# A change to a kernel

A Trainium2 kernel in raw Bass. Each change is traced through the code before it is run; then its result is given, and at the end why.

## The inputs

From the reference program:

~~~python
D_MODEL = 1024
BATCH = 1
SEQ = 1024
DEPTH = 1
CHUNK = 64
RNN_WIDTH = 1024
RNN_HEADS = 8
RNN_HEAD_DIM = RNN_WIDTH // RNN_HEADS
CONV_WIDTH = 4
LRU_C = 8.0
SGU_WIDTH = 1024
SGU_GROUPS = 8
SGU_GROUP_DIM = SGU_WIDTH // SGU_GROUPS
SGU_BLOCK = 2 * CHUNK
D_FF = 3 * D_MODEL
FFN_CONV_WIDTH = 3
N_BRANCHES = 2
N_MOD = 6
EPS = 1e-6
IN_COLS = 2 * RNN_WIDTH + 2 * SGU_WIDTH + N_BRANCHES * D_MODEL
kernel_name = "hybrid_rglru_sgu_convffn_block"
_drawn_inputs = setup_inputs
def setup_inputs(seed: int = 0) -> dict:
    key = jax.random.key(seed)
    ks = jax.random.split(key, 26)
    def nrm(k, shape, scale):
        return jax.random.normal(k, shape, jnp.float32) * scale
    a_c = jax.random.uniform(ks[12], (DEPTH, RNN_WIDTH), jnp.float32, 0.9, 0.999)
    s = a_c ** (1.0 / LRU_C)
    lru_lambda = jnp.log(s) - jnp.log1p(-s)
    return {
        "x": nrm(ks[0], (BATCH, SEQ, D_MODEL), 1.0),
        "c": nrm(ks[1], (BATCH, D_MODEL), 1.0),
        "w_ada": nrm(ks[2], (DEPTH, D_MODEL, N_MOD * D_MODEL), D_MODEL ** -0.5),
        "b_ada": nrm(ks[3], (DEPTH, N_MOD * D_MODEL), 0.02),
        "norm_mix_g": 1.0 + nrm(ks[4], (DEPTH, D_MODEL), 0.05),
        "w_in": nrm(ks[5], (DEPTH, D_MODEL, IN_COLS), D_MODEL ** -0.5),
        "rnn_conv_w": nrm(ks[6], (DEPTH, CONV_WIDTH, RNN_WIDTH), CONV_WIDTH ** -0.5),
        "rnn_conv_b": nrm(ks[7], (DEPTH, RNN_WIDTH), 0.02),
        "lru_w_a": nrm(ks[8], (DEPTH, RNN_HEADS, RNN_HEAD_DIM, RNN_HEAD_DIM), RNN_HEAD_DIM ** -0.5),
        "lru_b_a": nrm(ks[9], (DEPTH, RNN_WIDTH), 0.02),
        "lru_w_x": nrm(ks[10], (DEPTH, RNN_HEADS, RNN_HEAD_DIM, RNN_HEAD_DIM), RNN_HEAD_DIM ** -0.5),
        "lru_b_x": nrm(ks[11], (DEPTH, RNN_WIDTH), 0.02),
        "lru_lambda": lru_lambda,
        "sgu_ln_g": 1.0 + nrm(ks[13], (DEPTH, SGU_WIDTH), 0.05),
        "sgu_ln_b": nrm(ks[14], (DEPTH, SGU_WIDTH), 0.02),
        "sgu_w_s": nrm(ks[15], (DEPTH, SGU_GROUPS, SGU_BLOCK, SGU_BLOCK), SGU_BLOCK ** -0.5),
        "sgu_b_s": 1.0 + nrm(ks[16], (DEPTH, SGU_GROUPS, SGU_BLOCK), 0.1),
        "w_branch_a": nrm(ks[17], (DEPTH, RNN_WIDTH, D_MODEL), RNN_WIDTH ** -0.5),
        "w_branch_b": nrm(ks[18], (DEPTH, SGU_WIDTH, D_MODEL), SGU_WIDTH ** -0.5),
        "w_out": nrm(ks[19], (DEPTH, D_MODEL, D_MODEL), D_MODEL ** -0.5),
        "norm_ffn_g": 1.0 + nrm(ks[20], (DEPTH, D_MODEL), 0.05),
        "w_up": nrm(ks[21], (DEPTH, D_MODEL, 2 * D_FF), D_MODEL ** -0.5),
        "ffn_conv_w": nrm(ks[22], (DEPTH, FFN_CONV_WIDTH, 2 * D_FF), FFN_CONV_WIDTH ** -0.5),
        "ffn_conv_b": nrm(ks[23], (DEPTH, 2 * D_FF), 0.02),
        "w_down": nrm(ks[24], (DEPTH, D_FF, D_MODEL), D_FF ** -0.5),
        "norm_final_g": 1.0 + nrm(ks[25], (D_MODEL,), 0.05),
    }
def setup_inputs(seed=0):
    import zlib
    import numpy as np
    out = dict(_drawn_inputs(seed))
    spreads = {}
    factors = {'lru_b_a': 38.301,
     'lru_b_x': 8.0,
     'sgu_ln_g': 6.996,
     'sgu_ln_b': 28.588,
     'ffn_conv_b': 6.072,
     'rnn_conv_b': 3.577,
     'sgu_b_s': 3.564,
     'norm_ffn_g': 2.725}
    for name, (base, spread) in spreads.items():
        noise = np.random.default_rng([zlib.crc32(name.encode()), seed]).standard_normal(out[name].shape)
        drawn = base * np.exp(spread * noise) if base else spread * noise
        out[name] = __import__('jax').numpy.asarray(drawn.astype(out[name].dtype))
    for name, factor in factors.items():
        out[name] = (out[name] * factor).astype(out[name].dtype)
    return out
~~~

## The kernel

This version passes the check below. Parts that the changes do not touch are left out, as marked.

~~~python
from contextlib import ExitStack
import concourse.bass as bass
from concourse import mybir
F32 = mybir.dt.float32
F32R = mybir.dt.float32r
ALU = mybir.AluOpType
ACT = mybir.ActivationFunctionType
AX = mybir.AxisListType.X
P = 128
HALF = 512
EPS = 1e-6
LRU_C = 8.0
def build(nc, a, out):
    _, S, D = a["x"].shape
    KT = D // P
    NB = S // P
# ... lines 17 to 20 left out
    CW = a["rnn_conv_w"].shape[1]
# ... lines 22 to 31 left out
    for t, rows in enumerate(ROWS):
        at = 0
# ... lines 34 to 48 left out
    w_pa, w_pb, w_o = (tiles_of(x) for x in ("w_branch_a", "w_branch_b", "w_out"))
# ... lines 50 to 54 left out
    with ExitStack() as ctx:
        def sem(name):
            return ctx.enter_context(nc.semaphore(name))
        BASE = (nc.sbuf_base + 31) // 32 * 32
        KB = 1024
        TILE = 4 * S
        OFF = {}
        at = BASE
# ... lines 63 to 68 left out
        def place(name, shape, dt, region, offset=0):
            return nc.alloc_sbuf_tensor_at(name, [P] + shape, dt, offset=OFF[region] + offset)
        QUAD = 8 * HALF * 4
        KH = KT // 2
# ... lines 73 to 108 left out
        tg = [place(f"tg{i}", [S], F32, "T", (1 + i) * TILE) for i in range(2)]
# ... lines 110 to 115 left out
        ya_raw = [place("ya_raw0", [KH, S], F32, "H", 3 * QUAD), place("ya_raw1", [KH, S], F32, "Y")]
        yb_split = [place(f"yb_split{k}", [2, S], F32R, "Y", ((1 + k // 2) % 4) * QUAD + k % 2 * 2 * TILE) for k in range(KT)]
        merged_split = place("merged_split", [KT, 2, S], F32R, "H")
# ... lines 119 to 126 stand in the diff
                    [place(f"ada_ring{2 + i}", [D], F32, "H", 3 * QUAD + i * TILE) for i in range(2)]]
        ada_acc = [place("ada_acc0", [D], F32, "X", 7 * TILE), place("ada_acc1", [D], F32, "H", 3 * QUAD + 2 * TILE)]
        n22, n12 = (place(n, [KH, HALF], F32, "H", (i + 1) * QUAD) for i, n in enumerate(("n22", "n12")))
# ... lines 130 to 147 left out
        qf = place("qf", [S], F32, "H", QUAD)
        sqf = [place(f"sqf{i}", [HALF], F32, "H", QUAD + TILE + i * 4 * HALF) for i in range(4)]
        fin = place("fin", [KT, S], F32, "Y")
        otok = place("otok", [NB, D], F32, "Y", 8 * TILE)
# ... lines 152 to 172 left out
        rs = const("rs", [KT])
# ... lines 174 to 185 left out
        XSLOT = (1, 2, 3)
# ... lines 187 to 189 left out
        ps = [ctx.enter_context(nc.psum_tensor(f"ps{i}", [P, 2, HALF], F32)) for i in range(4)]
        def flat(t):
            return t[:, :, :].rearrange("p h t -> p (h t)")
# ... lines 193 to 201 left out
        rbc_kept, acc_ready, row_sum, row_ready, cols_ready, s1_ready, shift_ready = (
            sem(x) for x in ("rbc_kept", "acc_ready", "row_sum", "row_ready", "cols_ready", "s1_ready", "shift_ready"))
        tn_ready, norm_hi, norm_lo, spilled = sem("tn_ready"), sem("norm_hi"), sem("norm_lo"), sem("spilled")
        u_made, sum_hi, sum_lo = sem("u_made"), sem("sum_hi"), sem("sum_lo")
# ... lines 206 to 213 left out
        tg_ready, tg_spilled, tg_back = sem("tg_ready"), [sem(f"tg_spilled{i}") for i in range(2)], [sem(f"tg_back{i}") for i in range(2)]
# ... lines 215 to 220 left out
        yb_hi, yb_lo, ma_done, mb_done, mg_hi, mg_lo = (
            sem(x) for x in ("yb_hi", "yb_lo", "ma_done", "mb_done", "mg_hi", "mg_lo"))
        ring_landed, ring_used = [sem(f"ring_landed{s}") for s in range(2)], sem("ring_used")
# ... lines 224 to 228 left out
        ss_ready, ss_root, diag_ready, rbc_ready, nt_ready = (
            sem(x) for x in ("ss_ready", "ss_root", "diag_ready", "rbc_ready", "nt_ready"))
        dsh_ready, t_made = sem("dsh_ready"), sem("t_made")
# ... lines 232 to 236 left out
        tile_done, down_used, fin_ready, sqf_ready, qf_added = (
            sem(x) for x in ("tile_done", "down_used", "fin_ready", "sqf_ready", "qf_added"))
        o_psum, o_act, o_dve, stored = (sem(x) for x in ("o_psum", "o_act", "o_dve", "stored"))
        H = [slice(h * HALF, (h + 1) * HALF) for h in range(2)]
        HB = NB // 2
# ... lines 242 to 249 stand in the diff
        SEQ += [("M", 0)] + [("D", (KT // 2) * c + i) for c in range(len(CHUNKS)) for i in range(KT // 2)] + [("L", 0)]
        PLAIN = 2
        LATE = (PLAIN + 1, PLAIN + 3)
        ND = KT + KT * len(CHUNKS)
        assert CHUNKS[-1][1] == NP
        AT = {item: pos for pos, item in enumerate(SEQ)}
        BANKS = [(ps[2], ps[1]), (ps[0], ps[3])]
        V_BLOCK = {AT["G", 2 + b] if b < 6 else AT["ZU", b - 6]: b for b in range(NB)}
        ADA_AT = {AT["A", 1]: 0, AT["A", 2]: 1, AT["B", 0]: 2, AT["B", 1]: 3}
# ... lines 259 to 264 stand in the diff
            if item in (("U", 0), ("B", 3)):
                return ("A11", "A21", "A12", "A22")
# ... lines 267 to 271 left out
        first_op, n_ops, used_at, slot_of, loads, s_slots, block_unit = {}, 0, {}, [], {}, {}, {}
# ... lines 273 to 303 left out
        NB3, N3 = first_op["B", 3], first_op["O", 3]
# ... lines 305 to 321 left out
        def prev_unit(pos, kind, back=1):
            return SEQ[pos - back][1] if pos >= back and SEQ[pos - back][0] == kind else None
        def outputs_read(pos, tile):
# ... lines 325 to 333 left out
            if kind == "M":
                return down_used, KT - 1 + tile
# ... lines 336 to 344 stand in the diff
        gate_keep = nc.dram_tensor("gate_keep", (P, 2 * KT, S), F32, kind="Internal").ap()
        block = ctx.enter_context(nc.Block())
        @block.sync
        def _(sp):
# ... lines 349 to 360 left out
            def weights(pos, start=0, stop=4):
                kind, u = item = SEQ[pos]
                for name, slot, freed_by in loads[item][start:stop]:
                    if freed_by is not None:
                        sp.wait_ge(f_lo, freed_by + 1)
                    if kind in "ML":
                        i = int(name[1])
                        src = w_down[:, 2 * NP + (2 if kind == "L" else 0) + i % 2, i // 2 * HALF:(i // 2 + 1) * HALF]
                        dst = raw[slot][:, :, :].rearrange("p k c -> p (k c)")
                    elif kind == "D":
                        (k0, k1), m = CHUNKS[u // (KT // 2)], 2 * (u % (KT // 2)) + int(name[1]) - 1
                        src = w_down.rearrange("p (k t) c -> p t k c", t=2)[:, int(name[2]) - 1, k0:k1, m * P:(m + 1) * P]
                        dst = raw[slot][:, 0:k1 - k0, :]
                    else:
# ... lines 375 to 381 stand in the diff
            def load_block_diag(m):
                if m:
# ... lines 384 to 386 left out
            def spill_gate(g, s):
                sp.wait_ge(tg_ready, 2 * g + s + 1)
                place_of = int((g, s) == (0, 1)) if g < 2 else s
                sp.dma_start(gate_keep[:, 2 * g + s, :], tg[place_of][:, :]).then_inc(tg_spilled[place_of], 16)
            def gate_back(i):
                for s in range(2):
                    if i == 0:
                        sp.wait_ge(yb_ready, KT)
# ... lines 395 to 401 stand in the diff
                    if k >= 2:
                        sp.wait_ge(ring_used, KT * e + k - 1)
                    elif e == 0:
                        sp.wait_ge(yb_lo, KT)
                    elif e == 2:
                        sp.wait_ge(*used_at[first_op["B", 0] - 1])
                    else:
                        sp.wait_ge(ring_used, KT * e)
# ... lines 410 to 428 left out
            for pos in range(2, NF):
# ... lines 430 to 463 left out
                if SEQ[now] == ("ZU", 1):
                    sp.wait_ge(mixed_ready, NB)
# ... lines 466 to 468 left out
                if SEQ[now] == ("ZU", 3):
                    sp.wait_ge(*used_at[first_op["ZU", 3]])
                    sp.dma_start(ya_raw[1][:, :, :], ya_keep[:, KH:KT, :]).then_inc(kept_back[1], 16)
# ... lines 472 to 480 stand in the diff
                kind, n = PLACE_OF[part]
                if PER_PAIR[kind] * j + n > 1:
                    sp.wait_ge(part_out[kind], 16 * (PER_PAIR[kind] * j + n - 1))
                src = (part_b[hid_slot(2 * j)], part_t[hid_slot(2 * j + 1)], part_3[hid_slot(2 * j)])[kind]
                sp.dma_start(hid_keep[:, BLOCK_ORDER.index(part), :, j, :], src[:, :, :].bitcast(F32)).then_inc(part_out[kind], 16)
# ... lines 486 to 536 left out
        def _(pool):
# ... lines 538 to 542 left out
            def weight_sums(item, parts=(0, 1)):
                n0, at = first_op[item], s_slots[item]
                made = 4 * block_unit[item]
                a11, a21, a22, a12, s1 = (raw[at[x][0]][:, 0:depth[n0], :] for x in ("A11", "A21", "A22", "A12", "S1"))
                if 0 in parts:
                    if at["S1"][1] is not None:
                        pool.wait_ge(f_lo, at["S1"][1] + 1)
                    pool.wait_ge(at["A21"][1], at["A21"][2])
                    pool.wait_ge(at["A22"][1], at["A22"][2])
                    nc.gpsimd.tensor_tensor(s1, a21, a22, ALU.add).then_inc(s_made, 1)
                    pool.wait_ge(at["A11"][1], at["A11"][2])
                    pool.wait_ge(s_made, made + 1)
                    nc.gpsimd.tensor_tensor(a21, a11, a21, ALU.subtract).then_inc(s_made, 1)
                if 1 in parts:
                    pool.wait_ge(f_lo, n0 + 1)
                    pool.wait_ge(s_made, made + 2)
                    nc.gpsimd.tensor_tensor(a11, s1, a11, ALU.subtract).then_inc(s_made, 1)
                    pool.wait_ge(f_lo, n0 + 2)
                    pool.wait_ge(at["A12"][1], at["A12"][2])
                    pool.wait_ge(s_made, made + 3)
                    nc.gpsimd.tensor_tensor(s1, a12, a11, ALU.subtract).then_inc(s_made, 1)
            for pos in range(2, AT["A", 0]):
# ... lines 565 to 569 left out
                if SEQ[pos] == ("ZV", 0):
# ... lines 571 to 597 stand in the diff
                    pool.wait_ge(sum_lo, IN_LO + O_PARTS + 4)
                    nc.gpsimd.tensor_copy(qf[:, H[h]], sqf[i % 4][:, :]).then_inc(qf_added, 1)
                else:
                    pool.wait_ge(qf_added, i)
                    nc.gpsimd.tensor_tensor(qf[:, H[h]], qf[:, H[h]], sqf[i % 4][:, :], ALU.add).then_inc(qf_added, 1)
        @block.tensor
        def _(pe):
            PRODUCTS = ((0, 0), (0, 1), (1, 0))
            def token_sums(psum, h, q=q):
                for j in range(HB):
                    last = nc.tensor.matmul(psum[:, j:j + 1], q[:, h * HALF + j * P:h * HALF + (j + 1) * P],
                                            ones[:, 0:1], start=True, stop=True)
                last.then_inc(ss_ready, 1)
# ... lines 611 to 642 left out
            COLS = ps[3][:, 1, :]
# ... lines 644 to 698 left out
            def three(bank, left, lk, right, rk, first, last, onto=False):
                for w, x in PRODUCTS:
                    done = nc.tensor.matmul(bank, left[:, w, lk, :], right[:, x, rk, :],
# ... lines 702 to 710 stand in the diff
            def unit(pos, t_base=None, between=None, chunk=None):
                act_t, val_t = BANKS[pos % 2]
# ... lines 713 to 715 left out
                def t_ready(i):
                    if t_base is not None:
                        pe.wait_ge(sum_lo, t_base + i)
# ... lines 719 to 886 left out
                        branch_tile(s, k)
# ... lines 888 to 919 stand in the diff
                for k in range(KT):
# ... lines 921 to 951 left out
            def first_unit():
# ... lines 953 to 968 left out
                right = (b12, b22)
                for k, s in turns:
                    if s == 0:
                        pe.wait_ge(norm_lo, 2 * KT + k + 1)
                    done = three(BANKS[0][s][:, 1, :], wop[(NU + 2 * (k // KH) + s) % 4], k % KH, right[k // KH], k % KH,
                                 k == 0, k == KT - 1)
# ... lines 975 to 980 stand in the diff
                bank = BANKS[pos % 2][m % 2]
                if m < 2:
                    set_free(pos, m)
                else:
                    pe.wait_ge(down_used, m - 1)
# ... lines 986 to 995 left out
            def last_down(i):
                h, m = divmod(i, KT)
                n0 = first_op["L", 0]
                if i < 4:
                    if i % 2 == 0:
                        set_free(len(SEQ) - 1, i // 2)
                else:
                    pe.wait_ge(down_used, ND + i - 3)
                for kk in range(2):
                    n = n0 + 2 * (m // 4) + kk
                    ready(n)
                    pe.wait_ge(hid_lo, kk + 3)
                    x_of = hid[hid_slot(2 * NP + 2 + kk)]
                    for w, x in PRODUCTS:
                        done = nc.tensor.matmul(quarter[i % 4], wop[n % 4][:, w, m % 4, :], x_of[:, x, H[h]],
                                                start=(kk == 0 and w == 0 and x == 0), stop=(kk == 1 and w == 1))
                done.then_inc(tile_done, 1)
            first_unit()
            for pos in range(NF + 1, len(SEQ) - 1):
# ... lines 1015 to 1018 left out
                elif kind == "D":
                    unit(pos, chunk=u // (KT // 2))
                elif u >= PLAIN:
# ... lines 1022 to 1059 stand in the diff
            def hi(n):
                slot, landed, count = slot_of[n]
                act.wait_ge(landed, count)
                if n >= 4:
                    act.wait_ge(*used_at[n - 4])
                nc.scalar.activation(wop[n % 4][:, 0, 0:depth[n], :], raw[slot][:, 0:depth[n], :], ACT.Copy).then_inc(f_hi, 1)
            def snap(pos, i):
                act_t, val_t = BANKS[pos % 2]
# ... lines 1068 to 1070 left out
                dst, src = ((p1, val_t[:, 0, :]), (p5, act_t[:, 1, :]), (u2, val_t[:, 0, :]))[i]
# ... lines 1072 to 1283 left out
            for pos in range(2, AT["A", 0]):
# ... lines 1285 to 1288 left out
                for w in range(7):
# ... lines 1290 to 1331 left out
                    if m is not None and w == 4:
                        gate_pair(m, BANKS[(pos - 1) % 2])
                        decay(m, hi, n0 + 8)
                    if m is not None and w == 6:
# ... lines 1336 to 1346 stand in the diff
                for w in range(4):
                    if SEQ[pos] == ("A", 0):
# ... lines 1349 to 1353 left out
                            yb_high(k)
                    if kind == "B" and i and w == 2:
# ... lines 1356 to 1375 stand in the diff
                    act.wait_ge(q2_added, m)
                nc.scalar.activation(sq_o[:, :], xT[:, m, :], ACT.Square).then_inc(sq2_ready, 1)
            for i in range(3):
# ... lines 1379 to 1394 stand in the diff
            hi(N3 + 3)
            proj_square(5)
            def square(m, h, read, added, done):
                act.wait_ge(read, added)
                nc.scalar.activation(sq[:, H[h]], xT[:, m, H[h]], ACT.Square).then_inc(done, 1)
            def token_root(h, psum, count):
                act.wait_ge(ss_ready, count)
                nc.scalar.activation(rs[:, HB * h:HB * h + HB], psum[:, 0:HB], ACT.Sqrt, bias=epsc, scale=1.0 / D)\
                    .then_inc(ss_root, 1)
# ... lines 1404 to 1505 left out
            for pos in range(NF + PLAIN, len(SEQ) - 1):
# ... lines 1507 to 1517 left out
                for w in range(7):
# ... lines 1519 to 1553 left out
                    if w == 6 and kind == "U":
                        tap(u, 0, pos)
                        if u == PLAIN:
# ... lines 1557 to 1562 stand in the diff
                if i >= 4:
                    act.wait_ge(qf_added, i - 3)
                nc.scalar.activation(sqf[i % 4][:, :], xT[:, m, H[h]], ACT.Square).then_inc(sqf_ready, 1)
                nc.scalar.activation(fin[:, m, H[h]], xT[:, m, H[h]], ACT.Identity, scale=C("norm_final_g", m))\
                    .then_inc(fin_ready, 1)
# ... lines 1568 to 1574 stand in the diff
                finish(i)
# ... lines 1576 to 1588 stand in the diff
        def _(dve):
# ... lines 1590 to 1595 left out
            def step(ins):
                dve.wait_ge(vch, step_number(ins))
            def lo(n):
                dve.wait_ge(f_hi, n + 1)
                kd = depth[n]
                V.tensor_tensor(wop[n % 4][:, 1, 0:kd, :], raw[slot_of[n][0]][:, 0:kd, :], wop[n % 4][:, 0, 0:kd, :].bitcast(F32),
                                ALU.subtract).then_inc(f_lo, 1)
            def join(pos, i):
                act_t, val_t = BANKS[pos % 2]
# ... lines 1605 to 1649 left out
            def mod_pieces(p, ks):
                acc, mine = part_acc[p], [k for k in range(KT) if k not in PE_ROWS[p]]
                for k in ks:
# ... lines 1653 to 1655 left out
                    else:
                        ins = V.scalar_tensor_tensor(acc[:, :], ada_w[p][:, k, :], cact[:, k:k + 1], acc[:, :], ALU.mult, ALU.add)
# ... lines 1658 to 1865 left out
            def ada_piece(e, k):
# ... lines 1867 to 1872 left out
                else:
                    dve.wait_ge(ring_used, KT * e + k)
                    V.scalar_tensor_tensor(acc[:, :], w[:, :], cact[:, k:k + 1], acc[:, :], ALU.mult, ALU.add)\
                     .then_inc(ring_used, 1)
                if k == KT - 1:
                    dve.wait_ge(ring_used, KT * e + KT)
                    dve.sem_inc(ada_sum, 1)
            def mod_part(e, bank):
# ... lines 1881 to 1905 stand in the diff
                gate = gate_a if kind == "A" else gate_b
                for w in range(4):
                    if SEQ[pos] == ("A", 0):
# ... lines 1909 to 1929 left out
                    if w == 2:
                        gate(2 * i)
# ... lines 1932 to 1966 stand in the diff
            def rms_diag(h):
                dve.wait_ge(ss_root, 1 + h)
                step(inverse_root(h))
# ... lines 1970 to 1992 left out
            def proj_half(s, h):
# ... lines 1994 to 1998 left out
                V.scalar_tensor_tensor(xT[:, m, H[h]], ps[s][:, h, :], g1h[:, m:m + 1], xT[:, m, H[h]],
                                       ALU.mult, ALU.add).then_inc(x2_ready if h else x2_half, 1)
            for i in range(3):
                pos = AT["O", i]
                n0 = first_op["O", i]
                for w in range(7):
                    if w >= 4:
# ... lines 2006 to 2022 stand in the diff
                        proj_evict(pos, 0)
            proj_evict(AT["O", 2], 1)
# ... lines 2025 to 2264 left out
                    if w == 6 and kind == "D":
                        evict(pos, 0)
# ... lines 2267 to 2272 stand in the diff
                dve.wait_ge(tile_done, KT + i + 1)
                V.scalar_tensor_tensor(xT[:, m, H[h]], quarter[i % 4], mod[:, 5 * KT + m:5 * KT + m + 1],
# ... lines 2275 to 2292 stand in the diff
            dve.wait_ge(diag_ready, 4)
            for i in range(HB, NB):
# ... lines 2295 to 2309 left out
~~~

## The check

Each version is built for the chip and then run in the instruction-level simulator with its race detector on. The run must end, and the outputs must be finite and agree with the reference within bounds. A version can fail by a data race, a semaphore race, a deadlock, NaN or inf, wrong values, a read of memory that it has not written, or a refusal by the build. The simulator fills memory that was never written with NaN and refuses most reads of bytes that still belong to an earlier tile. The race detector takes semaphore waits and drains, with what follows from them, as order. Queue order serves between TensorE's matmuls and transposes, except in the row-tile case below; on another engine it does not order a compute instruction's write after an earlier compute instruction's read, whatever the distance. It also counts as data races, when nothing orders them, two engines on one PSUM bank and 32-partition quadrant, reads included; two matmuls from different row tiles of one tiling mode into one bank and quadrant; and two Pool instructions in which different Q7 cores both read or both write the same 16 partitions, the cores being counted from each operand's start partition. A wait on an engine's compute instruction covers its earlier compute instructions. Most reads of SBUF or PSUM bytes last written under another tensor's name are refused, padding included.

## Change 1, to the kernel above

~~~diff
--- before.py
+++ after.py
@@ -119,8 +119,7 @@
         xT = place("xT", [KT, S], F32, "X")
         mt = place("mt", [S], F32, "T", 3 * TILE)
         to1q, to2q, to3q, to4q = (quad(f"to{i + 1}q", "Y", at * QUAD) for i, at in enumerate((1, 2, 3, 0)))
-        to1w, to3w, to4w = (place(f"to{i}w", [KH, HALF], F32, "Y", at * QUAD + QUAD // 2) for i, at in ((1, 2), (3, 3), (4, 0)))
-        to2w = xT[:, 0:KH, 0:HALF]
+        to2_last = place("to2_last", [HALF], F32, "T", 3 * TILE)
         snap_o1, snap_o5 = (place(n, [HALF], F32, "T", 2 * TILE + i * 4 * HALF) for i, n in enumerate(("snap_o1", "snap_o5")))
         sq_o = place("sq_o", [S], F32, "T", TILE)
         ada_ring = [[place("ada_ring0", [D], F32, "X", 6 * TILE), place("ada_ring1", [D], F32, "T", 3 * TILE)],
@@ -242,8 +241,9 @@
         SEQ = [("G", 0), ("G", 1)] + [("R", m) for m in range(KT)] + [("ZV", i) for i in range(4)]
         SEQ += [("G", g) for g in range(2, KT)] + [(kind, i) for kind in ("ZU", "A", "B", "O") for i in range(4)]
         NF = len(SEQ)
-        IN_SUMS, IN_HI, IN_LO = 4, 2 + 2 * KH, 4
-        O_SUMS, O_PARTS = 3, 7
+        IN_HI, IN_LO = 2 + 2 * KH, 4
+        O_SUMS, O_PARTS = 4 * KH, 8
+        O_ORDER = ("t1", "t2", "t1_last", "t2_last", "t3", "t3_last", "t4", "t4_last")
         SEQ += [("U", u) for u in range(FT)]
         NP = FT // 2 - 2
         CHUNKS = [(c, c + DK) for c in range(0, NP, DK)]
@@ -259,6 +259,8 @@
         SUMS_AT = {AT["A", 2]: 0, AT["A", 3]: 1, AT["B", 1]: 2, AT["B", 3]: 3}
         def plain(item):
             return item[0] in "ABML" or item in (("G", 0), ("O", 3)) or item[0] == "U" and item[1] < PLAIN
+        def row_of(t):
+            return t // 2 + KH * (t % 2)
         def left_of(item):
             if item[0] in "ML":
                 return [f"D{i}" for i in range(4)]
@@ -336,9 +338,9 @@
             if kind == "D":
                 return down_used, KT + 2 * u + tile + 1
             return taps_done, 2 * u + tile + 1
-        def branch_end(kind, m):
-            n0 = first_op[kind, m // 2]
-            return used_at[n0 + (2 + m % 2 if (kind, m // 2) == ("B", 3) else 2 * (m % 2) + 1)]
+        def branch_end(kind, t):
+            n0 = first_op[kind, t // 2]
+            return used_at[n0 + (2 + t % 2 if (kind, t // 2) == ("B", 3) else 2 * (t % 2) + 1)]
         x_keep = nc.dram_tensor("x_keep", (P, KT, S), F32, kind="Internal").ap()
         ya_keep = nc.dram_tensor("ya_keep", (P, KT, S), F32, kind="Internal").ap()
         hid_keep = nc.dram_tensor("hid_keep", (P, 7, 2, FT // 2, HALF), F32, kind="Internal").ap()
@@ -375,7 +377,7 @@
                         row, half = int(name[1]) - 1, int(name[2]) - 1
                         w, c0 = {"R": (w_in, row * D + u * P), "ZU": (w_in, 2 * D + (2 * u + row) * P),
                                  "ZV": (w_in, 3 * D + (2 * u + row) * P), "G": (w_in, 4 * D + (2 * (u if u > 1 else name[0] == "B") + row) * P),
-                                 "A": (w_pa, (2 * u + row) * P), "B": (w_pb, (2 * u + row) * P),
+                                 "A": (w_pa, (u + KH * row) * P), "B": (w_pb, (u + KH * row) * P),
                                  "O": (w_o, (2 * u + row) * P), "U": (w_up, (u + row * FT) * P)}[kind]
                         src, dst = w[:, KH * half:KH * half + KH, c0:c0 + P], raw[slot][:, :, :]
                     sp.dma_start(dst, src).then_inc(raw_land[slot], 16)
@@ -395,7 +397,7 @@
                         sp.wait_ge(tg_spilled[s], 16 * (7 if s else 9))
                     else:
                         sp.wait_ge(ma_done if i <= 4 else mb_done, 2 * (i - 1) % KT + s + 1)
-                    sp.dma_start(tg[s][:, :], gate_keep[:, 2 * i + s, :]).then_inc(tg_back[s], 16)
+                    sp.dma_start(tg[s][:, :], gate_keep[:, KT * (i // KH) + i % KH + KH * s, :]).then_inc(tg_back[s], 16)
             def ada_pieces(e, start, stop):
                 ring = ada_ring[e // 2]
                 for k in range(start, stop):
@@ -472,9 +474,8 @@
                 if SEQ[now] == ("O", 0):
                     sp.wait_ge(spilled, 16)
                     sp.wait_ge(mg_lo, KT)
-                    sp.wait_ge(u_made, IN_SUMS + 5)
-                    sp.wait_ge(sum_lo, IN_LO + 5)
-                    for i, ks in enumerate((slice(0, 2), slice(2, KH), slice(KH, KT))):
+                    for i, (ks, part) in enumerate(((slice(0, 2), "t3"), (slice(2, KH), "t3_last"), (slice(KH, KT), "t4_last"))):
+                        sp.wait_ge(sum_lo, IN_LO + O_ORDER.index(part) + 1)
                         sp.dma_start(xT[:, ks, :], x_keep[:, ks, :]).then_inc(x_landed[i], 16)
             def part_to_dram(j, part):
                 sp.wait_ge(*lo_made(j, part))
@@ -571,27 +572,12 @@
                     pool.wait_ge(ws_landed, 16)
                     nc.gpsimd.affine_select(out=ws_raw[:, :, :], in_=ws_raw[:, :, :], compare_op=ALU.is_ge, fill=0.0, base=0,
                                             pattern=[[0, G], [-1, P]], channel_multiplier=1).then_inc(ws_masked, 1)
-            def merged_sum(dst, left, right):
-                nc.gpsimd.tensor_tensor(dst, left, right, ALU.subtract).then_inc(u_made, 1)
-            weight_sums(("O", 0), (0,))
-            pool.wait_ge(*used_at[NB3 + 1])
-            pool.wait_ge(mb_done, KH)
-            merged_sum(to1w[:, 0:2, :], xT[:, 0:2, H[1]], xT[:, 0:2, H[0]])
-            merged_sum(to1w[:, 2:KH, :], xT[:, 2:KH, H[1]], xT[:, 2:KH, H[0]])
-            weight_sums(("O", 0), (1,))
-            pool.wait_ge(*used_at[NB3 + 3])
-            pool.wait_ge(mb_done, KT - 1)
-            merged_sum(to3w[:, 0:3, :], xT[:, KH:KT - 1, H[1]], xT[:, 0:3, H[1]])
-            pool.wait_ge(mb_done, KT)
-            merged_sum(to3w[:, 3:KH, :], xT[:, KT - 1:KT, H[1]], xT[:, 3:KH, H[1]])
-            pool.wait_ge(t_made, 3)
-            merged_sum(to4w[:, :, :], xT[:, KH:KT, H[0]], to2w)
-            weight_sums(("O", 1))
-            weight_sums(("O", 2))
+            for i in range(3):
+                weight_sums(("O", i))
             for pos in range(NF + PLAIN, len(SEQ) - 1):
                 if SEQ[pos][0] != "M":
                     weight_sums(SEQ[pos])
-            for i in range(2 * KT):
+            for i in range(2 * KT - 1):
                 h = i // KT
                 pool.wait_ge(sqf_ready, i + 1)
                 if i % KT == 0:
@@ -702,9 +688,11 @@
                                             start=(first and w == 0 and x == 0), stop=(last and w == 1),
                                             skip_group_check=onto)
                 return done
-            def product7(bank, n, right, onto=False):
+            def product7(bank, n, right, onto=False, row_ready=None):
                 ready(n)
                 for k in range(depth[n]):
+                    if row_ready is not None and k in row_ready:
+                        pe.wait_ge(*row_ready[k])
                     done = three(bank, wop[n % 4], k, right, k, not onto and k == 0, k == depth[n] - 1, onto)
                 done.then_inc(used, 1)
             UP_BLOCKS = (b11, t1q, t2q, b22, t3q, b21, t4q)
@@ -888,32 +876,30 @@
             last_branch(AT["B", 3])
             def merged_block(row, column):
                 return merged_split[:, row * KH:row * KH + KH, :, H[column]].rearrange("p k x t -> p x k t")
+            def part_ready(part):
+                return sum_lo, IN_LO + O_ORDER.index(part) + 1
             def proj_unit(pos):
                 act_t, val_t = BANKS[pos % 2]
                 i, n0, snaps = SEQ[pos][1], first_op[SEQ[pos]], 3 * block_unit[SEQ[pos]]
+                rows = [None] * 7
+                if i == 0:
+                    rows = [{0: (mg_lo, KT - 3), KH - 1: (mg_lo, KT - 1)}]
+                    rows += [{0: part_ready(t), KH - 1: part_ready(f"{t}_last")} for t in ("t1", "t2")]
+                    rows += [{0: (mg_lo, KT)}, {0: part_ready("t3"), KH - 1: part_ready("t3_last")}, None,
+                             {0: part_ready("t4_last")}]
                 set_free(pos, 1)
-                product7(val_t[:, 0, :], n0, merged_block(0, 0))
+                product7(val_t[:, 0, :], n0, merged_block(0, 0), False, rows[0])
                 set_free(pos, 0)
-                if i == 0:
-                    pe.wait_ge(sum_lo, IN_LO + 3)
-                product7(act_t[:, 1, :], n0 + 1, to1q)
+                product7(act_t[:, 1, :], n0 + 1, to1q, False, rows[1])
                 pe.wait_ge(snapped, snaps + 1)
-                if i == 0:
-                    pe.wait_ge(sum_lo, IN_LO + 5)
-                product7(val_t[:, 0, :], n0 + 2, to2q, True)
+                product7(val_t[:, 0, :], n0 + 2, to2q, True, rows[2])
                 pe.wait_ge(snapped, snaps + 2)
-                if i == 0:
-                    pe.wait_ge(mg_lo, KT)
-                product7(act_t[:, 1, :], n0 + 3, merged_block(1, 1), True)
+                product7(act_t[:, 1, :], n0 + 3, merged_block(1, 1), True, rows[3])
                 pe.wait_ge(snapped, snaps + 3)
-                if i == 0:
-                    pe.wait_ge(sum_lo, IN_LO + 6)
-                product7(val_t[:, 0, :], n0 + 4, to3q, True)
+                product7(val_t[:, 0, :], n0 + 4, to3q, True, rows[4])
                 product7(act_t[:, 0, :], n0 + 5, merged_block(1, 0))
                 pe.wait_ge(joined, snaps + 2)
-                if i == 0:
-                    pe.wait_ge(sum_lo, IN_LO + 7)
-                product7(val_t[:, 0, :], n0 + 6, to4q, True)
+                product7(val_t[:, 0, :], n0 + 6, to4q, True, rows[6])
             for i in range(3):
                 proj_unit(AT["O", i])
             def proj_half(s, h, middle=None, later=None):
@@ -975,6 +961,7 @@
                     if k in (KH - 1, KT - 1):
                         done.then_inc(used, 1)
             LB, OB = BANKS[(len(SEQ) - 1) % 2], BANKS[len(SEQ) % 2]
+            OUT_BANK = (OB[0], OB[1], LB[0], OB[0], OB[1], LB[0], LB[1], OB[0])
             quarter = [LB[0][:, 0, :], LB[0][:, 1, :], LB[1][:, 0, :], LB[1][:, 1, :]]
             def middle_down(m, pos):
                 n0 = first_op["M", 0]
@@ -1022,38 +1009,40 @@
                     unit(pos, t_base=IN_LO + O_PARTS if u == PLAIN else None)
                 else:
                     second_unit(pos)
-            def out_block(i, upto=KT, start=0):
-                psum = OB[i % 2]
-                if i >= 2 and start == 0:
-                    pe.wait_ge(o_act, i - 1)
-                    pe.wait_ge(o_dve, i - 1)
-                for m in range(start, upto):
-                    if i % HB == 0 or i % HB == 1:
+            def out_block(i):
+                psum = OUT_BANK[i]
+                if i == 0:
+                    pe.wait_ge(ss_root, 3)
+                elif i == 2:
+                    pe.wait_ge(down_used, ND + 2 * KT - 2)
+                elif i == 6:
+                    pe.wait_ge(ss_root, 4)
+                elif i > 2:
+                    freed = i - OUT_BANK[:i][::-1].index(psum)
+                    pe.wait_ge(o_act, freed)
+                    pe.wait_ge(o_dve, freed)
+                for m in range(KT):
+                    if i % HB == 0:
                         pe.wait_ge(fin_ready, KT * (i // HB) + m + 1)
                     last = nc.tensor.transpose(blocks(psum)[:, m, :], fin[:, m, i * P:(i + 1) * P], ident[:, :])
-                if upto == KT:
-                    last.then_inc(o_psum, 1)
+                last.then_inc(o_psum, 1)
             for i in range(KT + 4):
                 last_down(i)
             pe.wait_ge(qf_added, KT)
             pe.wait_ge(down_used, ND)
             token_sums(OB[0][:, 0, :], 0, qf)
             last_down(KT + 4)
-            pe.wait_ge(ss_root, 3)
             out_block(0)
             out_block(1)
-            last_down(KT + 5)
-            last_down(KT + 6)
+            for i in range(KT + 5, 2 * KT):
+                last_down(i)
             out_block(2)
             out_block(3)
-            last_down(KT + 7)
-            out_block(4)
             pe.wait_ge(down_used, ND + 2 * KT)
             pe.wait_ge(qf_added, 2 * KT)
-            token_sums(quarter[0], 1, qf)
-            out_block(5)
-            out_block(6)
-            out_block(7)
+            token_sums(LB[1][:, 0, :], 1, qf)
+            for i in range(HB, NB):
+                out_block(i)
         @block.scalar
         def _(act):
             epsc = eps_t[:, 0:1]
@@ -1336,11 +1325,13 @@
                         hi(n0 + 9)
                     if w == 6 and kind != "R":
                         OUT[kind](pos, 0)
-            def merged_high(k):
-                act.wait_ge(mb_done, k + 1)
-                if k >= 6:
+            def merged_high(t):
+                act.wait_ge(mb_done, t + 1)
+                if row_of(t) == KT - 2:
+                    act.wait_ge(ring_used, 4 * KT)
+                if row_of(t) == KT - 1:
                     act.wait_ge(mod_ready, 4)
-                nc.scalar.activation(merged_split[:, k, 0, :], xT[:, k, :], ACT.Copy).then_inc(mg_hi, 1)
+                nc.scalar.activation(merged_split[:, row_of(t), 0, :], xT[:, row_of(t), :], ACT.Copy).then_inc(mg_hi, 1)
             for pos in range(AT["A", 0], AT["B", 3]):
                 kind, i = SEQ[pos]
                 n0 = first_op[kind, i]
@@ -1356,20 +1347,29 @@
                         merged_high(2 * i - 2)
                         merged_high(2 * i - 1)
                     hi(n0 + w + 3)
-            def to_high(dst, src, sums, n):
-                act.wait_ge(sums, n)
-                nc.scalar.activation(dst, src, ACT.Copy).then_inc(sum_hi, 1)
+            to_of = {"t1": (to1q[:, :, 0:KH - 1, :], xT[:, 0:KH - 1, H[0]]), "t1_last": (to1q[:, :, KH - 1, :], xT[:, KH - 1, H[0]]),
+                     "t2": (to2q[:, :, 0:KH - 1, :], xT[:, KH:KT - 1, H[1]]), "t2_last": (to2q[:, :, KH - 1, :], to2_last[:, :]),
+                     "t3": (to3q[:, :, 0:KH - 1, :], xT[:, 0:KH - 1, H[1]]), "t3_last": (to3q[:, :, KH - 1, :], xT[:, KH - 1, H[1]]),
+                     "t4": (to4q[:, :, 0:KH - 1, :], xT[:, KH:KT - 1, H[0]]), "t4_last": (to4q[:, :, KH - 1, :], xT[:, KT - 1, H[0]])}
+            to_sum = {"t1_last": O_SUMS - 3, "t2_last": O_SUMS - 2, "t3_last": O_SUMS - 1, "t4_last": O_SUMS}
+            def to_high(part):
+                dst, src = to_of[part]
+                act.wait_ge(t_made, to_sum[part] if part in to_sum else O_SUMS - 4)
+                if part in ("t1", "t2"):
+                    act.wait_ge(*used_at[NB3 + 1])
+                if part in ("t3", "t4"):
+                    act.wait_ge(*used_at[NB3 + 3])
+                nc.scalar.activation(dst[:, 0], src, ACT.Copy).then_inc(sum_hi, 1)
             hi(NB3 + 3)
             merged_high(4)
             merged_high(5)
             hi(NB3 + 4)
             hi(NB3 + 5)
-            to_high(to1q[:, 0, 0:2, :], to1w[:, 0:2, :], u_made, IN_SUMS + 1)
-            to_high(to2q[:, 0, 0:2, :], to2w[:, 0:2, :], t_made, 1)
-            to_high(to1q[:, 0, 2:KH, :], to1w[:, 2:KH, :], u_made, IN_SUMS + 2)
+            to_high("t1")
+            to_high("t2")
             hi(NB3 + 6)
             merged_high(6)
-            to_high(to2q[:, 0, 2, :], to2w[:, 2, :], t_made, 2)
+            to_high("t1_last")
             def proj_square(m):
                 act.wait_ge(x2_ready, m + 1)
                 if m:
@@ -1379,16 +1379,20 @@
                 pos = AT["O", i]
                 n0 = first_op["O", i]
                 for w in range(7):
+                    if i == 0 and w == 1:
+                        hi(n0 + 3)
+                        to_high("t2_last")
+                        merged_high(7)
                     if w in (1, 2, 3):
                         snap(pos, w - 1)
                     if i == 0 and w == 1:
-                        to_high(to2q[:, 0, 3, :], to2w[:, 3, :], t_made, 3)
-                        merged_high(7)
+                        to_high("t3")
+                        to_high("t3_last")
                     if i == 0 and w == 3:
-                        to_high(to3q[:, 0, :, :], to3w[:, :, :], u_made, IN_SUMS + 4)
-                    if i == 0 and w == 5:
-                        to_high(to4q[:, 0, :, :], to4w[:, :, :], u_made, IN_SUMS + 5)
-                    hi(n0 + w + 3)
+                        to_high("t4")
+                        to_high("t4_last")
+                    if i or w:
+                        hi(n0 + w + 3)
                     if i and w in (0, 1):
                         proj_square(2 * i - 2 + w)
             proj_square(4)
@@ -1557,6 +1561,7 @@
                             part_high(j, "t2")
             hi(n_ops - 1)
             LB, OB = BANKS[(len(SEQ) - 1) % 2], BANKS[len(SEQ) % 2]
+            OUT_BANK = (OB[0], OB[1], LB[0], OB[0], OB[1], LB[0], LB[1], OB[0])
             def finish(i):
                 h, m = divmod(i, KT)
                 act.wait_ge(down_used, ND + i + 1)
@@ -1568,7 +1573,7 @@
             def out_half(i):
                 act.wait_ge(o_psum, i + 1)
                 act.wait_ge(diag_ready, 3 + i // HB)
-                nc.scalar.activation(otok[:, i, H[0]], OB[i % 2][:, 0, :], ACT.Identity, scale=rs[:, i:i + 1])\
+                nc.scalar.activation(otok[:, i, H[0]], OUT_BANK[i][:, 0, :], ACT.Identity, scale=rs[:, i:i + 1])\
                     .then_inc(o_act, 1)
             root_table()
             for i in range(KT + 4):
@@ -1576,13 +1581,12 @@
             token_root(0, OB[0][:, 0, :], 3)
             finish(KT + 4)
             out_half(0)
-            finish(KT + 5)
             out_half(1)
-            finish(KT + 6)
+            for i in range(KT + 5, 2 * KT):
+                finish(i)
             out_half(2)
-            finish(KT + 7)
             out_half(3)
-            token_root(1, LB[0][:, 0, :], 4)
+            token_root(1, LB[1][:, 0, :], 4)
             for i in range(HB, NB):
                 out_half(i)
         @block.vector
@@ -1881,25 +1885,39 @@
                 dve.wait_ge(ada_psum, e + 1)
                 V.tensor_tensor(mod[:, (e + 2) * KT:(e + 3) * KT], bank[:, 0, 0:KT], C("b_ada", (e + 2) * KT, KT), ALU.add)\
                  .then_inc(mod_ready, 1)
-            def gate_a(m):
-                dve.wait_ge(*branch_end("A", m))
-                dve.wait_ge(tg_back[m % 2], 16 * (m // 2 + 1))
+            def gate_a(t):
+                m = row_of(t)
+                dve.wait_ge(*branch_end("A", t))
+                dve.wait_ge(tg_back[t % 2], 16 * (t // 2 + 1))
                 dve.wait_ge(yb_lo, m + 1)
-                V.scalar_tensor_tensor(xT[:, m, :], tg[m % 2][:, :], 1.0, flat(BANKS[AT["A", m // 2] % 2][m % 2]),
+                V.scalar_tensor_tensor(xT[:, m, :], tg[t % 2][:, :], 1.0, flat(BANKS[AT["A", t // 2] % 2][t % 2]),
                                        ALU.add, ALU.mult).then_inc(ma_done, 1)
-            def gate_b(m):
-                dve.wait_ge(*branch_end("B", m))
-                dve.wait_ge(tg_back[m % 2], 16 * (KT // 2 + m // 2 + 1))
-                if m:
-                    dve.wait_ge(mb_done, m)
-                step(V.scalar_tensor_tensor(mt[:, :], tg[m % 2][:, :], 1.0, flat(BANKS[AT["B", m // 2] % 2][m % 2]),
+            def gate_b(t):
+                m = row_of(t)
+                dve.wait_ge(*branch_end("B", t))
+                dve.wait_ge(tg_back[t % 2], 16 * (KT // 2 + t // 2 + 1))
+                if t:
+                    dve.wait_ge(mb_done, t)
+                step(V.scalar_tensor_tensor(mt[:, :], tg[t % 2][:, :], 1.0, flat(BANKS[AT["B", t // 2] % 2][t % 2]),
                                             ALU.add, ALU.mult))
-                dve.wait_ge(ma_done, m + 1)
+                dve.wait_ge(ma_done, t + 1)
                 V.tensor_tensor(xT[:, m, :], xT[:, m, :], mt[:, :], ALU.add).then_inc(mb_done, 1)
-            def merged_low(k):
-                dve.wait_ge(mg_hi, k + 1)
-                V.tensor_tensor(merged_split[:, k, 1, :], xT[:, k, :], merged_split[:, k, 0, :].bitcast(F32),
-                                ALU.subtract).then_inc(mg_lo, 1)
+            def merged_low(t):
+                dve.wait_ge(mg_hi, t + 1)
+                V.tensor_tensor(merged_split[:, row_of(t), 1, :], xT[:, row_of(t), :],
+                                merged_split[:, row_of(t), 0, :].bitcast(F32), ALU.subtract).then_inc(mg_lo, 1)
+            def merged_sum(dst, left, right):
+                V.tensor_tensor(dst, left, right, ALU.subtract).then_inc(t_made, 1)
+            def pair_sums(k):
+                upper, lower = xT[:, k, :], xT[:, KH + k, :]
+                dve.wait_ge(mg_lo, 2 * k + 2)
+                merged_sum(upper[:, H[0]], upper[:, H[1]], upper[:, H[0]])
+                dve.wait_ge(t_made, 4 * k + 1)
+                merged_sum(upper[:, H[1]], lower[:, H[1]], upper[:, H[1]])
+                dve.wait_ge(t_made, 4 * k + 2)
+                merged_sum(lower[:, H[1]], lower[:, H[1]], upper[:, H[0]])
+                dve.wait_ge(t_made, 4 * k + 3)
+                merged_sum(lower[:, H[0]], lower[:, H[0]], lower[:, H[1]])
             for pos in range(AT["A", 0], AT["B", 3]):
                 kind, i = SEQ[pos]
                 n0 = first_op[kind, i]
@@ -1932,35 +1950,39 @@
                     if kind == "B" and i and w == 2:
                         merged_low(2 * i - 2)
                         merged_low(2 * i - 1)
-            def to2_part(*ks):
-                part = slice(ks[0], ks[-1] + 1)
-                dve.wait_ge(u_made, IN_SUMS + (1 if ks[-1] < 2 else 2))
-                dve.wait_ge(mb_done, KH + ks[-1] + 1)
-                V.tensor_tensor(to2w[:, part, :], xT[:, KH + ks[0]:KH + ks[-1] + 1, H[1]], to1w[:, part, :], ALU.subtract)\
-                 .then_inc(t_made, 1)
-            def to_low(dst, src, high, n):
-                dve.wait_ge(sum_hi, IN_HI + n)
-                V.tensor_tensor(dst, src, high.bitcast(F32), ALU.subtract).then_inc(sum_lo, 1)
+                    if kind == "B" and i and w == 3:
+                        pair_sums(i - 1)
+            to_of = {"t1": (to1q[:, :, 0:KH - 1, :], xT[:, 0:KH - 1, H[0]]), "t1_last": (to1q[:, :, KH - 1, :], xT[:, KH - 1, H[0]]),
+                     "t2": (to2q[:, :, 0:KH - 1, :], xT[:, KH:KT - 1, H[1]]), "t2_last": (to2q[:, :, KH - 1, :], to2_last[:, :]),
+                     "t3": (to3q[:, :, 0:KH - 1, :], xT[:, 0:KH - 1, H[1]]), "t3_last": (to3q[:, :, KH - 1, :], xT[:, KH - 1, H[1]]),
+                     "t4": (to4q[:, :, 0:KH - 1, :], xT[:, KH:KT - 1, H[0]]), "t4_last": (to4q[:, :, KH - 1, :], xT[:, KT - 1, H[0]])}
+            def to_low(part):
+                dst, src = to_of[part]
+                dve.wait_ge(sum_hi, IN_HI + O_ORDER.index(part) + 1)
+                V.tensor_tensor(dst[:, 1], src, dst[:, 0].bitcast(F32), ALU.subtract).then_inc(sum_lo, 1)
             gate_b(5)
             lo(NB3 + 3)
             merged_low(4)
             merged_low(5)
+            pair_sums(2)
             lo(NB3 + 4)
             lo(NB3 + 5)
             mod_part(3, BANKS[(AT["B", 3] - 1) % 2][0])
-            to2_part(0, 1)
-            to_low(to1q[:, 1, 0:2, :], to1w[:, 0:2, :], to1q[:, 0, 0:2, :], 1)
-            dve.wait_ge(sum_lo, IN_LO + 1)
-            to_low(to2q[:, 1, 0:2, :], to2w[:, 0:2, :], to2q[:, 0, 0:2, :], 2)
-            to_low(to1q[:, 1, 2:KH, :], to1w[:, 2:KH, :], to1q[:, 0, 2:KH, :], 3)
+            to_low("t1")
+            to_low("t2")
             gate_b(6)
-            to2_part(2)
             lo(NB3 + 6)
+            merged_low(6)
+            dve.wait_ge(mg_lo, KT - 1)
+            merged_sum(xT[:, KH - 1, H[0]], xT[:, KH - 1, H[1]], xT[:, KH - 1, H[0]])
             gate_b(7)
-            to2_part(3)
-            to_low(to2q[:, 1, 2, :], to2w[:, 2, :], to2q[:, 0, 2, :], 4)
-            to_low(to2q[:, 1, 3, :], to2w[:, 3, :], to2q[:, 0, 3, :], 5)
-            merged_low(6)
+            dve.wait_ge(t_made, O_SUMS - 3)
+            merged_sum(to2_last[:, :], xT[:, KT - 1, H[1]], xT[:, KH - 1, H[0]])
+            to_low("t1_last")
+            lo(NB3 + 7)
+            to_low("t2_last")
+            merged_sum(xT[:, KH - 1, H[1]], xT[:, KT - 1, H[1]], xT[:, KH - 1, H[1]])
+            merged_low(7)
             def inverse_root(h):
                 part = rs[:, HB * h:HB * h + HB]
                 return V.reciprocal(part, part)
@@ -2006,17 +2028,21 @@
                         join(pos, w - 4)
                     if i and w == 0:
                         proj_evict(pos - 1, 1)
-                    if i == 0 and w == 3:
-                        to_low(to3q[:, 1, :, :], to3w[:, :, :], to3q[:, 0, :, :], 6)
-                    if i == 0 and w == 5:
-                        to_low(to4q[:, 1, :, :], to4w[:, :, :], to4q[:, 0, :, :], 7)
-                    lo(n0 + w + 3)
-                    if i == 0 and w == 0:
-                        merged_low(7)
+                    if i or w:
+                        lo(n0 + w + 3)
                     if i == 0 and w == 1:
+                        to_low("t3")
+                        to_low("t3_last")
+                        dve.wait_ge(mg_lo, KT)
+                        dve.wait_ge(t_made, O_SUMS - 2)
+                        merged_sum(xT[:, KT - 1, H[0]], xT[:, KT - 1, H[0]], to2_last[:, :])
+                    if i == 0 and w == 2:
                         dve.wait_ge(mod_ready, 4)
                         V.tensor_scalar(g1h[:, :], mod[:, 2 * KT:3 * KT], 0.5, None, ALU.mult)
                         step(modulation(s2, 4, "norm_ffn_g"))
+                    if i == 0 and w == 3:
+                        to_low("t4")
+                        to_low("t4_last")
                     if i and w in (0, 1):
                         add_square(2 * i - 2 + w)
                     if w == 6:
@@ -2267,6 +2293,7 @@
             evict(len(SEQ) - 2, 1)
             lo(n_ops - 1)
             LB, OB = BANKS[(len(SEQ) - 1) % 2], BANKS[len(SEQ) % 2]
+            OUT_BANK = (OB[0], OB[1], LB[0], OB[0], OB[1], LB[0], LB[1], OB[0])
             quarter = [LB[0][:, 0, :], LB[0][:, 1, :], LB[1][:, 0, :], LB[1][:, 1, :]]
             def last_evict(i):
                 h, m = divmod(i, KT)
@@ -2275,18 +2302,20 @@
                                        xT[:, m, H[h]], ALU.mult, ALU.add).then_inc(down_used, 1)
             def out_half(i):
                 dve.wait_ge(o_psum, i + 1)
-                V.tensor_scalar(otok[:, i, H[1]], OB[i % 2][:, 1, :], rs[:, i:i + 1], None, ALU.mult).then_inc(o_dve, 1)
+                V.tensor_scalar(otok[:, i, H[1]], OUT_BANK[i][:, 1, :], rs[:, i:i + 1], None, ALU.mult).then_inc(o_dve, 1)
             for i in range(KT + 5):
                 last_evict(i)
             dve.wait_ge(ss_root, 3)
             inverse_root(0).then_inc(diag_ready, 1)
             dve.wait_ge(diag_ready, 3)
             out_half(0)
-            last_evict(KT + 5)
             out_half(1)
-            last_evict(KT + 6)
+            for i in range(KT + 5, 2 * KT):
+                last_evict(i)
             out_half(2)
-            last_evict(KT + 7)
+            dve.wait_ge(sqf_ready, 2 * KT)
+            dve.wait_ge(qf_added, 2 * KT - 1)
+            V.tensor_tensor(qf[:, H[1]], qf[:, H[1]], sqf[(2 * KT - 1) % 4][:, :], ALU.add).then_inc(qf_added, 1)
             out_half(3)
             dve.wait_ge(ss_root, 4)
             inverse_root(1).then_inc(diag_ready, 1)
~~~

### Trace

**Step 1. The hunks in order.**
- Placement: `to1w`, `to3w`, `to4w`, `to2w` go. `to2_last` [512] F32 is new at region T, 3*TILE, where `mt` lies.
- Constants: `IN_SUMS` goes, `O_SUMS` 3→16, `O_PARTS` 7→8, `O_ORDER` is new.
- `row_of`, `branch_end`, the branch weight columns and the `gate_back` source take the tile order 0,4,1,5,2,6,3,7.
- SP: `x_landed` copies wait on `sum_lo` parts.
- Pool: merged sums go; the final loop drops its last trip.
- PE: `product7` gets per-row waits; output blocks use `OUT_BANK`.
- ACT: `merged_high` by `row_of`; `to_high` by part; `hi(n0+3)` moves.
- DVE: gates by `row_of`; `pair_sums` in place in `xT`; four "last" sums; the tail reorders and adds the last `qf` sum.

**Step 2. Tile order.** `row_of` gives t=0→0, 1→4, 2→1, 5→6, 6→3, 7→7. The weight column is `(u + KH * row) * P`: unit 0 makes tiles 0 and 4, unit 3 makes 3 and 7. `gate_back(0)` fetches rows 0 and 4, and `gate_back(4)` fetches 8 and 12, which is `KT` plus the same rows. The spill totals 9 and 7 are awaited in turn on SP at i=0, so row 4 (spilled from place 0) is covered by the s=0 wait. The orders agree.

**Step 3. Rows that share bytes with the ada buffers.** Row 6 of `xT` is `ada_ring0` (X, 6*TILE), and it is now written at t=5 rather than 6. `ADA_AT` puts e=1 in unit A2, and the printed `dve.wait_ge(ring_used, KT * e + KT)` closes those reads on DVE. The exact place of `gate_a(5)` is left out, but `gate_b(5)` after the B loop suggests odd tiles go in the following unit. Row 6 of `merged_split` lies on `ada_ring2` and `ada_ring3`; `act.wait_ge(ring_used, 4 * KT)` closes it. Row 7 holds `ada_acc1`, closed by `mod_ready` 4.

**Step 4. `pair_sums`, trips 0, 1, 2.** Trip k waits `mg_lo` 2k+2, so both splits of rows k and 4+k are finished. Upper H0 becomes t1; after `t_made` 4k+1 upper H1 becomes t3; after 4k+2 lower H1 becomes t2; after 4k+3 lower H0 becomes t4. Each overwritten half has had its readers awaited, and the formulas equal the removed ones. Twelve increments result, matching `O_SUMS - 4`.

**Step 5. Part counts.** The last sums take `t_made` to 13 (t1), 14 (t2), 15 (t3), 16 (t4), as `to_sum` states. `sum_lo` follows `O_ORDER`: eight parts. The DVE issues t1, t2, t1_last, t2_last, t3, t3_last, t4, t4_last, the same order as ACT. Counts agree. Whether an unseen line still names `IN_SUMS` cannot be told.

**Step 6. Yb buffers under the quads.** `to1q` and `to2q` lie on QUAD 1 and 2, that is `yb_split` k=0..3. ACT waits `used_at[NB3+1]` for t1 and t2, and `used_at[NB3+3]` for t3 and t4, before writing the other two. DVE lows follow through `sum_hi`.

**Step 7. The last row on DVE.** The printed order is:

`merged_low(6)`, `dve.wait_ge(mg_lo, KT - 1)`, `merged_sum(xT[:, KH - 1, H[0]], ...)` (`t_made` 13), `gate_b(7)`, `dve.wait_ge(t_made, O_SUMS - 3)`, `merged_sum(to2_last[:, :], xT[:, KT - 1, H[1]], xT[:, KH - 1, H[0]])`.

`gate_b(7)` has m = 7. It writes `mt` under `step`, which waits for that write. Then it issues `V.tensor_tensor(xT[:, m, :], xT[:, m, :], mt[:, :], ALU.add).then_inc(mb_done, 1)`. That instruction writes all of `xT` row 7 and reads all of `mt`.

Question: what holds the next `merged_sum` until this add finishes? It reads `xT` row 7, H[1], the add's output. It also writes `to2_last`, which is the first 2 KiB of `mt`'s bytes, the add's input.

The only wait between is `t_made` 13. Its thirteenth increment comes from the sum issued before `gate_b(7)`. A wait on a compute instruction covers its engine's earlier compute instructions, not later ones, so it says nothing about the add. The `step` inside `gate_b` covers the `mt` write, and `ma_done` 8 covers the A gates; both precede the add.

The removed `to2_part(3)` had `dve.wait_ge(mb_done, KH + ks[-1] + 1)`, that is `mb_done` 8. No replacement stands before the new sum. The Trainium skill's Vector engine page says the pipeline drain does not make a same-engine read-after-write safe without a semaphore. So a read after a write on row 7 and a write after a read on `mt`'s bytes are both unordered.

**Step 8. Could a hidden wrapper add the wait?** `V` is defined in unseen lines. Yet the printed code waits by hand elsewhere on DVE: `dve.wait_ge(mb_done, t)` before `mt` is rewritten, `dve.wait_ge(t_made, 4 * k + 1)` between sums, and `step(...)` where order is wanted. Printed lines therefore give no order for this pair.

**Step 9. Neighbours of the fault.** The t1_last sum reads row 3, written by `gate_b(6)`; `merged_low(6)` waits `mg_hi` 7, and ACT waited `mb_done` 7 first, so that one is ordered. After `to_low("t2_last")`, the wait on `sum_hi` follows `t_made` 14, which covers the earlier DVE instructions, so the t3_last sum is ordered. Only the `to2_last` sum is exposed.

**Step 10. Deadlock around O0.** ACT order is t1_last, `hi(n0+3)`, t2_last, `merged_high(7)`, snap 0, t3, t3_last, `hi(n0+4)`. DVE order is t1_last low, `lo(NB3+7)`, t2_last low, t3_last sum, `merged_low(7)`. `lo(NB3+7)` needs `hi(n0+3)`, which ACT issues after t1_last's high, and this needs only `t_made` 13. PE's first product waits `mg_lo` 5 then 7, available early; its second waits `sum_lo` 5 and 7. No cycle shows. SP's wait for t4_last needs weights to n0+6; their load position is left out.

**Step 11. The tail.** `out_block(2)` takes LB[0] after `down_used` ND+14, when tiles 12 and 13 are evicted. For i=3, `freed` = 3−2 = 1; for i=7, `freed` = 7−3 = 4. Block 6 takes LB[1] after `ss_root` 4, when the row sums there have been read. Block 0 takes OB[0] after `ss_root` 3. The DVE `qf` add waits `sqf_ready` 16 and `qf_added` 15, and PE waits 16. These hold.

**Step 12. Weighing.** One fault is firm: the `to2_last` sum has no wait on `gate_b(7)`'s final add, on every schedule, since both stand in fixed queue order. A data race reported by the detector is expected first, on `xT` row 7 or on `mt`'s bytes. The remaining doubt is what the unseen wrapper lines do.

Verdict before the run: it fails with a data race (chance of passing: 6 in 100).

### Result

The version failed with a data race.

~~~text
RaceCondition: Single-core race (core 0)
READ(xT_119) without proper synchronization with prior op WRITE(xT_119) which is DVE instruction #609, but this READ is only synchronized with DVE instructions through #608.
Prior Instruction I-15220 : DVE TensorTensor wait:S[ma_done]>=8 out=[dt.float32@xT_119_set+7168:[[8192, 128], [1, 1024]]] in=[dt.float32@xT_119_set+7168:[[8192, 128], [1, 1024]], dt.float32@mt_120_set:[[1024, 128], [1, 1024]]] op=AluOpType.add  update:S[mb_done]++1
Current Instruction I-15222 : DVE TensorTensor wait:S[t_made]>=13 out=[dt.float32@to2_last_125_set:[[512, 128], [1, 512]]] in=[dt.float32@xT_119_set+7680:[[8192, 128], [1, 512]], dt.float32@xT_119_set+3072:[[8192, 128], [1, 512]]] op=AluOpType.subtract  update:S[t_made]++1
~~~

## Trying a fix

Step 7 found this. I-15220 is the final add of `gate_b(7)`, DVE instruction #609, with `update:S[mb_done]++1`. I-15222 is the `to2_last` sum: its `t_made` 13 orders it only through #608. It needs `mb_done` at `KT`, covering the row 7 write and the `mt` read.

~~~diff
--- before.py
+++ after.py
@@ -1978,4 +1978,5 @@
             gate_b(7)
             dve.wait_ge(t_made, O_SUMS - 3)
+            dve.wait_ge(mb_done, KT)
             merged_sum(to2_last[:, :], xT[:, KT - 1, H[1]], xT[:, KH - 1, H[0]])
             to_low("t1_last")
~~~

The eighth `mb_done` increment comes from the add itself, so the wait orders both the read of row 7 and the write over `mt`. The add stands earlier in the same queue and depends on nothing after it, so no cycle arises and no count changes. The later last sums have their waits. What remains is a fault the first one hid, likely in left-out users of `xT` row 6, of region T or of the ada buffers. Chance of passing: 80 in 100.

The patched version passed the check.

The run confirms that the lack of this one wait was the whole fault for this check; the patched version was not run on a chip. It is a cure, and it keeps the change. The text before the patch says that "`t_made` 13 orders it only through #608", which is not exact. The thirteenth increment comes from the sum before #608; order through #608 likely comes from the `step` wait. The faults that the forecast feared in left-out users did not appear.

## Why change 1 failed

The check takes waits and drains, with what follows from them, as order, and among compute instructions lets queue order serve only between TensorE's matmuls and transposes, except in the row-tile case. So a write and a later read of the same bytes on the Vector engine need such an order between them. Before the change, `to2_part(3)` supplied it with `KH + ks[-1] + 1`, that is 8.

Chip: unclear. The Trainium skill's VectorE page says the drain does not make such a read safe. It measured a tile's tail stale in about the writer's last 32 bf16 columns, and this read runs to its row's end in fp32.

The trace in hindsight. Step 7 decided it, and step 9's finding that the neighbouring sums are ordered holds. The doubt in step 8, a wait hidden behind `V`, is settled: the message shows no such wait on the sum.

Step 10's unseen weight loads and step 5's possible leftover `IN_SUMS` rested on left-out lines. The patched version, which differs by one wait, builds and ends, so neither stops it. Step 3 inferred the place of `gate_a(5)` from `gate_b(5)`; that line stays unseen. The overlap on `mt` that step 7 added is real by the placements, but no message reports it.

To carry over. When sums move to the Vector engine and work in place, check each one against the last earlier instruction on that engine that writes what it reads or touches what it overwrites: a wait must cover that instruction, by a count that comes from it or from a later compute instruction on that engine or through a chain of waits that leads back to it, or a drain must stand between. Where a helper is removed, each order that its waits gave and that the new code still needs must come from somewhere.
